# A change to a kernel

A Trainium2 kernel in raw Bass. Each change is traced through the code before it is run; then its result is given, and at the end why.

## The inputs

From the reference program:

~~~python
D_MODEL = 1024
BATCH = 1
SEQ = 256
DEPTH = 2
GRID_W = 64
CTX_LEN = 256
N_MIXERS = 3
N_MOD = 9
D_FF = 2816
MACARON_W = 0.5
NORM_EPS = 1e-6
NEG_INF = -1e9
DA_HEADS = 8
DA_HEAD_DIM = 64
DA_Q_BLOCK = 128
ROPE_BASE = 10000.0
ROPE_PAIRS = DA_HEAD_DIM // 4
NA_HEADS = 16
NA_HEAD_DIM = D_MODEL // NA_HEADS
NA_ROWS = 8
NA_COLS = 16
RW_HEAD = 64
RW_HEADS = D_MODEL // RW_HEAD
RW_DECAY_LORA = 64
RW_AAA_LORA = 64
RW_GATE_LORA = 160
RW_LN_EPS = 64e-5
RMS_EPS = 1e-6
Q_BLOCK = 128
MLA_HEADS = 4
MLA_NOPE = 64
MLA_ROPE = 32
MLA_V = 64
MLA_Q_LORA = 256
MLA_KV_LORA = 128
MLA_WIDTH = MLA_HEADS * MLA_V
ROPE_THETA = 10000.0
GDN_HEADS = 4
GDN_DK = 128
GDN_DV = 128
GDN_CONV = 4
GDN_CHUNK = 64
GDN_WIDTH = GDN_HEADS * GDN_DV
MOBA_HEADS = 4
MOBA_DH = 64
MOBA_BLOCK = 256
MOBA_TOPK = 3
MOBA_WIDTH = MOBA_HEADS * MOBA_DH
T5_BUCKETS = 32
T5_MAX_DIST = 2048
MIX_WIDTH = MLA_WIDTH + GDN_WIDTH + MOBA_WIDTH
IN_COLS = sum(IN_SIZES)
_drawn_inputs = setup_inputs
def setup_inputs(seed=0):
    out = dict(first_inputs(seed))
    for name, value in second_inputs(seed + 1).items():
        if name != "x":
            out[name + "_2"] = value
    return out
def setup_inputs(seed=0):
    import zlib
    import numpy as np
    out = dict(_drawn_inputs(seed))
    spreads = {}
    factors = {'da_subln_g': 3.15,
     'na_rpb': 5.884,
     'norm_w_2': 6.126,
     'mla_q_norm_2': 8.0,
     'mla_kv_norm_2': 8.0,
     'gdn_norm_w_2': 8.0,
     't5_table_2': 3.663,
     'final_norm_w_2': 2.808}
    for name, (base, spread) in spreads.items():
        noise = np.random.default_rng([zlib.crc32(name.encode()), seed]).standard_normal(out[name].shape)
        drawn = base * np.exp(spread * noise) if base else spread * noise
        out[name] = __import__('jax').numpy.asarray(drawn.astype(out[name].dtype))
    for name, factor in factors.items():
        out[name] = (out[name] * factor).astype(out[name].dtype)
    return out
~~~

## The kernel

This version passes the check below. Parts that the changes do not touch are left out, as marked.

~~~python
from contextlib import ExitStack, contextmanager
import numpy as np
import concourse.bass as bass
from concourse import mybir
F32 = mybir.dt.float32
F32R = mybir.dt.float32r
ALU = mybir.AluOpType
ACT = mybir.ActivationFunctionType
AX = mybir.AxisListType
P = 128
D = 1024
DC = D // P
# ... lines 13 to 118 left out
        bank = self.first + self.n % self.count
# ... lines 120 to 126 left out
        before = [t.n for t, _ in tallies]
# ... lines 128 to 139 left out
def build(nc, A, out, const, tab_dram, rows_dram):
    with ExitStack() as ctx:
# ... lines 142 to 145 left out
        banks = ctx.enter_context(nc.psum_tensor("banks", [P, 8, 512], F32))
        psum = [banks[:, b, :] for b in range(8)]
# ... lines 148 to 264 left out
        V_C, V_CC, V_NW = 96, 104, 112
# ... lines 266 to 281 left out
        ada_rows = sem("ada_rows")
# ... lines 283 to 292 left out
        sums_full = sem("sums_full")
# ... lines 294 to 306 left out
        vec_step = sem("vec_step")
# ... lines 308 to 394 left out
        def da_items():
            for h in range(8):
                for t in range(TT):
                    nk = CTX if t < CTX // P else T
                    yield dict(
                        q=[bigc[64 * j:64 * j + 64, h, t * P:t * P + P] for j in range(2)],
                        k=[bigc[64 * j:64 * j + 64, 8 + h, 0:nk] for j in range(2)], nk=nk, scale=0.125,
# ... lines 402 to 502 left out
        STAGES = ["ffn00", "da", "ffn01", "ffn10", "na", "ffn11", "hy0", "hy1"]
        run = STAGES
        ADA_STAGES = ("ffn00", "ffn01")
        FILLS = {"ffn00": 2, "da": 1, "ffn01": 2, "ffn10": 2, "na": 1}
# ... lines 507 to 571 left out
        def fill_parts(st, j):
            if st == "na":
# ... lines 574 to 582 left out
        for st in run:
# ... lines 584 to 586 left out
            elif st in ("da", "na"):
# ... lines 588 to 593 left out
        def _(sp):
# ... lines 595 to 644 left out
            for st in run:
# ... lines 646 to 655 left out
                elif st == "da":
# ... lines 657 to 662 left out
                elif st == "na":
# ... lines 664 to 721 left out
        def shape_of(st):
            return (CTX, [1]) if st in ("ffn11", "na") else (0, [0, 1])
        def triple(st, k):
            return ring3[:, 0 if k == 0 else 1 + k % 2] if st.startswith("ffn") else bigc[:, 3 * k:3 * k + 3, :]
        SUB = {"ffn00": (0, 0), "da": (0, 1), "ffn01": (0, 2), "ffn10": (1, 0), "na": (1, 1), "ffn11": (1, 2)}
        ident, flip, ones, upto = c("ident"), c("flip"), c("ones"), c("upto")
        STEPS = MLA_QK ** -0.5
        @block.tensor
        def _(pe):
# ... lines 731 to 766 left out
            def fill_mul(st, j, o, ks=range(DC)):
                parts = fill_parts(st, j)
                if j == 0 and st in ADA_STAGES:
                    if ks[0] == 0:
                        ada_landed[0] += 16 * (FC // 2 + 1)
                        pe.wait_ge(ada_half[1], ada_landed[0])
                    ada_mul(chunks_of(parts), ada_half[0], ada_landed[0], o, ks)
                    return
                if ks[0] == 0:
                    fills[j].up(16 * len(parts))
                ada_mul(chunks_of(parts), fill_in[j], fills[j].now(), o, ks)
# ... lines 778 to 808 left out
                        pe.wait_ge(sum_ready, tl["sum"].up())
                    else:
                        pe.wait_ge(sq_ready, k + 1)
                    a = normsum if k is None else sqx[:, k, :]
                    for t in range(TT):
                        ins = mm(o[:, t * P:t * P + STAT_W], a[:, t * P:t * P + P], ones[:, 0:STAT_W],
                                 start=k == 4 and t == 0, stop=k is None and t == TT - 1)
                tl["sq"].up(DC)
                ins.then_inc(small_full, 1)
            def head_mul(m):
                ada_mul(adak[HEAD_SLOT[m]], ada_in[HEAD_SLOT[m]], HEAD_VALUE[m])
            def head_together(os, u0):
                w = weights(0, DC, 256)
                late = [x[:, 1, 0:DC * 256].rearrange("p (k n) -> p k n", k=DC) for x in (wh, wl)]
                def unit(k, j):
                    return product_step(os[j], both(late if j == 2 else w, k, slice(j % 2 * P, j % 2 * P + P)),
                                        both(u2, k, slice(0, T)), k == 0, k == DC - 1)
                for k in range(DC):
                    if k == 2:
                        head_mul(2)
                    elif k == 5:
                        head_mul(4)
                    pe.wait_ge(u_ready, u0 + 2 * (k + 1))
                    ins = [unit(k, 0)]
                    if k == 2:
                        ada_turn()
                    ins += [unit(k, j) for j in range(1, 2 if k < 4 else 3)]
                    if k == 3:
                        head_mul(3)
                        pe.wait_ge(w_half, tl["half"].up())
                        unit(0, 2)
                        ada_turn()
                        for e in range(1, 4):
                            unit(e, 2)
                return ins
            def first_sums():
                pe.wait_ge(sum_ready, tl["sum"].up())
                stats([[normsum[:, 0:SEQ], normsum[:, SEQ:2 * SEQ]]], SEQ // P)
            def last_sums():
                o, n = sbank(), tl["sq"].n
                tl["sq"].up(DC)
                for k in range(DC - 2, DC):
                    pe.wait_ge(sq_ready, n + k + 1)
                    for t in range(SEQ // P):
                        a = CTX + t * P
                        ins = mm(o[:, t * P:t * P + STAT_W], yT[:, k, a:a + P], ones[:, 0:STAT_W],
                                 start=k == DC - 2 and t == 0, stop=k == DC - 1 and t == SEQ // P - 1)
                ins.then_inc(small_full, 1)
            def prenorm():
                first_sums()
                last_sums()
                pe.wait_ge(hb_free[7], HB_USES[7] // LAYERS)
                spare(psum[7], 6)
                spread(SEQ)
                spare(psum[7], 6)
            def postnorm(st, c0):
                total, last8 = triple(st, 0), triple(st, DC - 1)
                l, sub = SUB[st]
                assert gemm.n % gemm.count == 0
                def column_sums(b, src, by, first=True, last=True):
                    for t in range((T - c0) // P):
                        a = c0 + t * P
                        ins = mm(psum[b][:, t * P:t * P + STAT_W], src[:, a:a + P], by(a // CTX),
                                 start=first and t == 0, stop=last and t == (T - c0) // P - 1)
                    return ins
                def all_ones(s):
                    return ones[:, 0:STAT_W]
                def one_and_gate2(s):
                    return wide(gate2[:, s, :], HALF_W)
                def gate(s):
                    return wide(coefG[:, 3 * l + sub, DC - 1, s:s + 1], STAT_W)
                for b in range(3):
                    pe.wait_ge(gemm_free[b], gemm.n // gemm.count)
                pe.wait_ge(sum_ready, tl["sum"].up())
                column_sums(0, total[:, 0], all_ones).then_inc(sums_full, 1)
                column_sums(1, total[:, 1], all_ones)
                pe.wait_ge(sq_ready, tl["sq"].up(DC))
                column_sums(2, last8[:, 0], one_and_gate2).then_inc(sums_full, 1)
                pe.wait_ge(gemm_free[3], gemm.n // gemm.count)
                column_sums(3, total[:, 2], all_ones, True, False)
# ... lines 889 to 900 stand in the diff
                if n == 2:
                    ada_turn(turned)
                if n:
                    fill_mul(st, n - 1, o)
                else:
                    spare(psum[7], 10)
            def product3(o, parts):
                for n, (a, b, wait) in enumerate(parts):
                    if wait is not None:
                        pe.wait_ge(*wait)
                    ins = product_step(o, a, b, n == 0, n == len(parts) - 1)
                return ins
            def product_step(o, a, b, first, last):
                mm(o, a[0], b[0], start=first, stop=False)
                mm(o, a[0], b[1], start=False, stop=False)
                return mm(o, a[1], b[0], start=False, stop=last)
            def together(os, ws, rhs, waits, rhs2=None):
                for k in range(DC):
                    pe.wait_ge(u_ready, waits[k])
                    ins = [product_step(o, both(ws[j // 2], k, slice(j % 2 * P, j % 2 * P + P)), (rhs2 if j == 2 and rhs2 else rhs)(k),
                                        k == 0, k == DC - 1) for j, o in enumerate(os)]
                return ins
            def weights(s, kc, width):
                pe.wait_ge(w_lo, tl["w"].up())
                return [w[:, s, 0:kc * width].rearrange("p (k n) -> p k n", k=kc) for w in (wh, wl)]
            def by_halves():
                pe.wait_ge(w_half, tl["half"].up())
                return [x[:, 0, :].rearrange("p (k n) -> p k n", k=DC) for x in (wh, wl)], (w_lo, tl["w"].up())
            def first_weights():
                w = weights(0, DC, 256)
                pe.wait_ge(w_half, tl["half"].up())
                return [w, [x[:, 1, 0:DC * 256].rearrange("p (k n) -> p k n", k=DC) for x in (wh, wl)]]
            def both(pair, *at):
                return [x[(slice(None), *at)] for x in pair]
            u2 = (uR[:, 0], uR[:, 1])
            g2 = (gR[:, 0], gR[:, 1])
            def out_proj(src, c0, kc, ready, r0, turned):
                def blocks(first, bs=range(4)):
                    for b in bs:
                        w = weights(b % 2, kc, P)
                        product3(gbank()[:, 0:T - c0],
                                 [(both(w, k, slice(0, P)), both(src, k, slice(c0, T)),
                                   (ready, r0 + k + 1) if first and b == 0 else None)
                                  for k in range(kc)]).then_inc(gemm_full, 1)
                if turned:
                    blocks(True, range(2))
                    ada_columns()
                    blocks(True, range(2, 4))
                    blocks(False, range(2))
                    ada_turn()
                    blocks(False, range(2, 4))
                else:
                    with repeat(pe, DC // 4, (gemm, 4), (tl["w"], 4)) as i:
                        blocks(True)
            def da_heads():
                items = list(da_items())
                u0, qkv0, v0 = tl["u"].n, tl["qkv"].n, tl["v"].n
                probn0, probT0 = tl["probn"].n, tl["probT"].n
                tl["u"].up(DC * 2)
                def ga(*key):
                    slot, before, _ = GA[key]
                    if before:
                        pe.wait_ge(ga_free[slot], before)
                    return psum[slot]
                ws = first_weights()
                os = [ga("unit", n) for n in range(-8, -5)]
                for ins in together(os, ws, lambda k: both(u2, k), [u0 + 2 * (k + 1) for k in range(DC)]):
                    ins.then_inc(ga_full, 1)
                w = weights(1, DC, 256)
                pe.wait_ge(ada_rows, tl["ada"].n)
                pe.wait_ge(ada_added, tl["ada"].n - 1)
                for n in DA_STEPS:
                    g, i = da_unit(n)
                    if i is not None:
                        if n >= -5 and i in (0, 2, 4):
                            w = weights((3 * g + i // 2) % 2, DC, 256)
                        if n >= -5:
                            o = ga("unit", n)
                        if i < 4:
                            j = i % 2
# ... lines 981 to 1133 left out
            def hybrid(l):
# ... lines 1135 to 1154 left out
                def turned(o, src):
# ... lines 1156 to 1158 left out
                for tok in HY_PE:
# ... lines 1160 to 1229 left out
                    elif kind == "T":
# ... lines 1231 to 1235 left out
                        turned(take(*tok), lambda h: cvo[:, src + h, t * P:t * P + P])
# ... lines 1237 to 1252 left out
                    elif kind == "TL":
                        t = at_[0]
                        pe.wait_ge(low_ready, count(l, HY_DVE, "KK", t))
                        turned(take(*tok), lambda h: LT[:, 4 * t + h, :])
                    elif kind == "TY":
                        t = at_[0]
                        pe.wait_ge(ym_ready, count(l, HY_DVE, "TL", t))
                        turned(take(*tok), lambda h: Ym[:, 4 * t + h, :])
# ... lines 1261 to 1279 left out
                    elif kind == "TX":
                        m, t = at_
                        pe.wait_ge(x_ready, x_count(l, m, t))
                        turned(take(*tok), lambda h: Xm[:, 4 * t + h, :])
# ... lines 1284 to 1469 left out
            for st in run:
# ... lines 1471 to 1522 left out
                elif st in ("da", "na"):
                    if st == "da":
# ... lines 1525 to 1554 left out
        def _(act):
# ... lines 1556 to 1580 left out
            def fill_bank(to):
                return psum[0] if to in ("da", "na") else psum[6]
# ... lines 1583 to 1593 left out
            def scaled(l, sub, k, streams, src=None, *free):
                for s in streams:
                    a = slice(s * CTX, s * CTX + SEQ)
                    e = slice((s - streams[0]) * CTX, (s - streams[0]) * CTX + SEQ)
                    do(A_(yT[:, k, a], yT[:, k, a] if src is None else src[:, e], ACT.Copy,
                          scale=coefG[:, 3 * l + sub, k, s:s + 1]), *([*free, gy_ready] if s == streams[-1] else []))
# ... lines 1600 to 1605 left out
            def shift(l, sub, streams, ks=range(DC)):
                for k in ks:
                    act.wait_ge(n_ready, tl["n"].up())
                    for s in streams:
                        a = slice(s * CTX, s * CTX + SEQ)
                        at_ = {"scale": coefA[:, 3 * l + sub, k, s:s + 1], "bias": mod[:, l, 3 * sub * DC + k, s:s + 1]}
# ... lines 1612 to 1649 left out
            def da_heads():
# ... lines 1651 to 1654 left out
                for n in DA_STEPS:
# ... lines 1656 to 1665 left out
                    if i is not None:
                        slot, _, full = GA["unit", n]
                        if i < 4:
                            act.wait_ge(ga_full, full)
                            do(A_(bigc[:, 8 * (i // 2) + 2 * g + i % 2, :], psum[slot], ACT.Copy, scale=1.0 if i // 2 else 0.125),
# ... lines 1671 to 1700 left out
            def na_heads():
                negm0, probn0, pv0 = tl["negm"].n, tl["probn"].n, tl["pv"].n
                for m in NA_STEPS:
# ... lines 1704 to 1713 left out
                    if i is not None:
                        slot, _, full = NG["unit", m]
                        if i < 4:
# ... lines 1717 to 1719 left out
                            else:
                                a = psum[slot]
                                back = bass.AP(tensor=a.tensor, offset=a.offset + P - 1, ap=[a.ap[0], [P, SEQ // P], [-1, P]])
                                do(A_(bigc[:, 2 * g + i - 2, CTX:T].rearrange("p (t n) -> p t n", n=P), back, ACT.Copy, scale=0.125),
# ... lines 1724 to 1747 left out
            def hybrid(l):
# ... lines 1749 to 1759 left out
                for tok in HY_ACT:
# ... lines 1761 to 1769 left out
                    elif kind == "We":
# ... lines 1771 to 1776 left out
                        if 3 <= n <= 8:
                            k0 = 2 * (n - 3)
                            do(A_(convin[:, k0:k0 + 2, PAD:PAD + SEQ], o3, ACT.Copy))
                            for k in range(2):
                                a = (l * CONV + CONV - 1) * 12 + k0 + k
                                do(A_(cvo[:, k0 + k, :], o3[:, k, :], ACT.Copy, scale=vec[:, 3, a:a + 1]),
# ... lines 1783 to 1792 left out
                        elif n in (12, 13, 14):
                            do(A_({12: mbq, 13: mbk, 14: mbv}[n], o3, ACT.Copy, scale=0.125 if n == 12 else 1.0), free, we_done)
# ... lines 1795 to 1810 left out
                    elif kind == "Ge":
                        act.wait_ge(gate_in, l + 1)
                        do(A_(gs[:, 6, :], gs[:, 4, :], ACT.Exp))
                        do(A_(gs[:, 7, :].rearrange("p (a n) -> p a n", a=2), gs[:, 0:2, 0:GH], ACT.Exp, scale=-1.0))
# ... lines 1815 to 1854 left out
                    elif kind == "Mq":
                        p = at_[0]
                        o, free = product(hg_full, *tok)
                        do(A_(mq[0:MLA_QK, 2 * p:2 * p + 2, :], o[0:MLA_QK, :].rearrange("p (a n) -> p a n", a=2), ACT.Copy,
                              scale=STEPS), free, mq_ready)
# ... lines 1860 to 1946 left out
            for st in run:
                c0, streams = shape_of(st)
                if st in SUB:
# ... lines 1950 to 1952 left out
                    else:
                        shift(l, sub, [0, 1] if st == "na" else streams)
# ... lines 1955 to 2043 left out
                elif st in ("da", "na"):
                    if st == "da":
# ... lines 2046 to 2048 left out
                    for k in range(DC):
# ... lines 2050 to 2052 left out
                        if k == (5 if st == "na" else 2):
# ... lines 2054 to 2065 left out
            for t in range(2):
                do(A_(stage[:, t, 0:512], psum[FIN_BANKS[0][t]], ACT.Copy, scale=stat[:, 1, 6 + t:7 + t]), rows_act)
        @block.gpsimd
        def _(pool):
# ... lines 2070 to 2075 left out
            for st in run:
                c0, streams = shape_of(st)
                if st == "da":
                    for h in range(8):
                        root(TT)
                if st in SUB:
                    c0 = CTX if st == "na" else c0
# ... lines 2083 to 2097 left out
        def _(dve):
# ... lines 2099 to 2171 left out
            def norm(to, c0, streams, k, rs):
                if to in SUB:
                    V.tensor_tensor(yT[:, k, c0:T], hT[:, k, c0:T], rs[:, 0:T - c0], ALU.mult).then_inc(n_ready, 1)
                else:
                    scale = vec[:, 0, V_NW + int(to[2]) * DC + k:V_NW + int(to[2]) * DC + k + 1]
                    stt(yT[:, k, CTX:T], hT[:, k, CTX:T], scale, rs[:, CTX - c0:T - c0]).then_inc(n_ready, 1)
            def low(to, streams, k):
                a = slice(CTX * streams[0], T)
                if k == 1 and FILLS.get(run[run.index(to) - 1]) == 2:
# ... lines 2181 to 2184 left out
            def head_norm(to):
# ... lines 2186 to 2200 left out
                low(to, [0, 1], 0)
                plain(6)
                low(to, [0, 1], 1)
                plain(7)
                low(to, [0, 1], 2)
                low(to, [0, 1], 3)
# ... lines 2207 to 2213 left out
                for k in range(4, DC):
                    low(to, [0, 1], k)
                dve.sem_inc(free, 1)
            def first_norm(to, c0, streams, b):
                rs, free = product(small)
                for k in range(DC + 1):
                    if k < DC:
                        norm(to, c0, streams, k, rs)
                    if k:
                        low(to, streams, k - 1)
# ... lines 2224 to 2247 left out
            def residual(st, c0, streams, chunk, to):
# ... lines 2249 to 2256 left out
                    if k:
                        do(V.tensor_tensor(total[:, :, c0:T], total[:, :, c0:T], triple(st, k)[:, :, c0:T], ALU.add))
                for k in range(DC - 1):
                    chunk(k)
                    if k:
                        summed(k - 1)
                    if (k < DC - 2) if feed else (k in (1, 3)):
                        rest_next()
                    elif k == DC - 3:
                        b = tl["split"].n
                        dve.wait_ge(w_hi, tl["split"].up())
                        rest_flat(b, 0, SLOT // 2)
                    dve.wait_ge(gy_ready, tl["gy"].up())
                    do(V.tensor_tensor(triple(st, k)[:, 2, c0:T], yT[:, k, c0:T], hT[:, k, c0:T], ALU.mult))
                    if k == DC - 2:
                        summed(k)
                        dve.sem_inc(sum_ready, 1)
                    if feed and c0 and k == DC - 2:
                        b = tl["split"].n
                    elif feed and k == DC - 3:
                        b = tl["split"].n
                        if not c0:
                            dve.wait_ge(n0_tail, tl["tail"].up())
                            rest_flat(b, TAIL, SLOT)
                if feed and c0:
                    pass
                elif feed:
                    dve.wait_ge(n0_half, tl["half"].up())
                    rest_flat(b, 0, SLOT // 2)
                else:
                    rest_flat(b, SLOT // 2, SLOT, w_lo)
                chunk(DC - 1)
                do(V.tensor_tensor(triple(st, DC - 1)[:, 2, c0:T], yT[:, DC - 1, c0:T], hT[:, DC - 1, c0:T], ALU.mult), p_ready)
                tl["sq"].up(DC)
                if feed and c0:
                    dve.wait_ge(n0_half, tl["half"].up())
                    rest_flat(b, 0, SLOT // 4)
                elif feed:
                    dve.wait_ge(w_hi, tl["split"].up())
                    rest_flat(b, SLOT // 2, TAIL, w_lo)
                first, x, root = stat[:, 0, 24:24 + nt], stat[:, 0, 20:20 + nt], stat[:, 1, 0:nt]
                def summed_in(n, at_=0):
                    return psum[n][:, 0:nt * P].rearrange("p (t n) -> p t n", n=P)[:, :, at_]
                dve.wait_ge(sums_full, tl["sums"].up())
                do(V.tensor_scalar(first, summed_in(0), 1.0 / D, EPS, ALU.mult, ALU.add))
                dve.wait_ge(sums_full, tl["sums"].up())
                do(stt(stat[:, 0, 0:nt], summed_in(2), 1.0 / D, first, ALU.mult, ALU.add), var_ready)
                do(V.tensor_copy(x, summed_in(1)))
                do(V.tensor_tensor(x, x, summed_in(2, HALF_W), ALU.add))
                if feed and c0:
                    rest_flat(b, SLOT // 4, SLOT // 2)
                else:
                    dve.wait_ge(n1_half, tl["cols"].up())
                    rest_columns(b + 1, 0, ks=slice(0, DC // 2))
                dve.wait_ge(root_ready, tl["root"].up())
                two_parts(0, nt)
                dve.wait_ge(sums_full, tl["sums"].up())
                do(V.tensor_tensor(x, x, root, ALU.mult))
                do(stt(x, summed_in(3), 2.0, x, ALU.mult, ALU.add))
                do(V.tensor_tensor(x, x, root, ALU.mult))
                do(stt(x, x, 1.0 / D, stat[:, 0, old:old + nt], ALU.mult, ALU.add))
                do(V.tensor_scalar(stat[:, 0, old:old + nt], x, EPS, None, ALU.max), var_ready)
                if feed and c0:
                    dve.wait_ge(w_hi, tl["split"].up())
                    rest_flat(b, SLOT // 2, SLOT, w_lo)
                else:
                    rest_columns(b + 1, 0, w_half, ks=slice(DC // 2, DC))
                b += 1
                r, free = product(small)
                scaled, added = [], []
                def scale(k):
                    if k == DC - 1:
                        dve.wait_ge(gy_ready, tl["gy"].up())
                    V.tensor_tensor(yT[:, k, c0:T], yT[:, k, c0:T], r[:, 0:T - c0], ALU.mult).then_inc(vec_step, 1)
                    scaled.append(own.up())
                def add(k):
                    dve.wait_ge(vec_step, scaled[k])
                    V.tensor_tensor(hT[:, k, c0:T], hT[:, k, c0:T], yT[:, k, c0:T], ALU.add).then_inc(vec_step, 1)
                    added.append(own.up())
                dve.wait_ge(root_ready, tl["root"].up())
# ... lines 2337 to 2343 stand in the diff
                rs, free2 = product(small)
# ... lines 2345 to 2350 stand in the diff
                        add(k + 1)
                    if k + 2 < DC:
                        scale(k + 2)
                low(to, streams, DC - 1)
                dve.sem_inc(free, 1)
                dve.sem_inc(free2, 1)
                if FILLS.get(st) == 2:
                    ada_add(psum[1] if to in ("da", "na") else psum[7])
                dve.wait_ge(w_hi, tl["split"].up())
                rest_columns(b, 1, w_lo)
            def split_heads(k, c0):
                dve.wait_ge(uh_ready, tl["uh"].up())
                V.tensor_tensor(uR[:, 1, k, c0:T], bigc[:, k, c0:T], uR[:, 0, k, c0:T].bitcast(F32),
                                ALU.subtract).then_inc(on_ready, 1)
            obank = [0]
            def da_heads():
                items = list(da_items())
                exp0, pv0 = tl["exp"].n, tl["pv"].n
                for n in DA_STEPS:
                    g, i = da_unit(n)
                    m = n + 1
                    if 0 <= m < len(items):
                        b, nk = m % 2, items[m]["nk"]
                        dve.wait_ge(sc_full, m + 1)
                        do(V.reduce_max(negm[:, b, 1, :], banks[:, 2 + 2 * b:4 + 2 * b, 0:nk], AX.X, negate=True), negm_ready)
                    if 0 <= n < len(items):
                        b, nk = n % 2, items[n]["nk"]
                        dve.wait_ge(exp_ready, exp0 + n + 1)
                        do(V.reciprocal(rsum[:, b, 1, 1:2], rsum[:, b, 0, 1:2]))
                        do(stt(lams[:, 5:6], rsum[:, b, 1, 1:2], lams[:, 4:5], sums1[:, n:n + 1]))
                        if n >= 2:
                            dve.wait_ge(tr_full, n - 1)
                        do(stt(probn[:, b, 0:nk], prob[:, b, 1, 0:nk], lams[:, 5:6], prob[:, b, 0, 0:nk], ALU.mult, ALU.add),
                           probn_ready)
                    if n > DA_STEPS[0] and split_unit(*da_unit(n - 1)):
                        rest_next()
                    h = da_head(n, 5)
                    if h is not None:
                        slot, _, full = GA["spread", h]
                        dve.wait_ge(ga_full, full)
                        do(stt(bigc[:, h, :], bigc[:, h, :], lams[:, 6:7], psum[slot]), ga_free[slot], head_ready)
                    h = da_head(n, 2)
                    if h is not None:
                        dve.wait_ge(pv_done, pv0 + 4 * h + 4)
                        do(V.tensor_copy(bigc[:, h, :], psum[7]), o_taken, o_ready)
                    h = da_head(n, 4)
                    if h is not None:
                        dve.wait_ge(root_ready, tl["root"].up())
                        two_parts(0, TT)
                    if i is not None:
                        if i >= 4:
                            slot, _, full = GA["unit", n]
                            dve.wait_ge(ga_full, full)
                            do(V.tensor_copy(vtok[:, i - 4, g * 256:g * 256 + 256], psum[slot][:, 0:256]), ga_free[slot], v_ready)
                        j = da_rot(n)
                        if j is not None:
                            x = bigc[:, 8 * (j // 2) + 2 * g + j % 2, CTX:T]
                            dve.wait_ge(qkv_ready, 4 * g + j + 1)
                            do(V.stream_shuffle(half[:, 0, 0:SEQ], x, SWAP16))
                            do(V.tensor_tensor(half[:, 0, 0:SEQ], half[:, 0, 0:SEQ], c("sin"), ALU.mult))
                            do(V.tensor_tensor(x, x, c("cos"), ALU.mult))
                            do(V.tensor_tensor(x, x, half[:, 0, 0:SEQ], ALU.add), rope_ready)
                    if n == DA_REST:
                        rest_next()
                    h = da_head(n, 3)
                    if h is not None:
                        slot, _, full = GA["stats", h]
                        es = sums1[:, h * TT:(h + 1) * TT]
                        do(stt(es, es, EPS, es))
                        dve.wait_ge(ga_full, full)
                        do(stt(stat[:, 0, 0:TT], psum[slot][:, 0:TT], 1.0 / P, es, ALU.mult, ALU.add), ga_free[slot], var_ready)
                    for h in range(8):
                        if n == max(25 + h, 4 * h + 9):
                            split_heads(h, 0)
                    if n in DA_TURNS:
                        slot = GA["turn", n][0]
                        ada_add(psum[slot], ga_free[slot])
                tl["exp"].up(len(items))
                tl["pv"].up(len(items))
                tl["sq"].up(8)
# ... lines 2431 to 2779 left out
            for st in run:
                c0, streams = shape_of(st)
                to = run[run.index(st) + 1] if st != run[-1] else None
                if st == run[0]:
                    head_norm(st)
                if st.startswith("ffn"):
# ... lines 2786 to 2861 left out
                    residual(st, c0, streams, add, to)
                elif st in ("da", "na"):
                    if st == "da":
# ... lines 2865 to 2879 left out
                    residual(st, c0, streams, copied, to)
# ... lines 2881 to 2909 left out
~~~

## The check

Each version is built for the chip and then run in the instruction-level simulator with its race detector on. The run must end, and the outputs must be finite and agree with the reference within bounds. A version can fail by a data race, a semaphore race, a deadlock, NaN or inf, wrong values, a read of memory that it has not written, or a refusal by the build. The simulator fills memory that was never written with NaN and refuses most reads of bytes that still belong to an earlier tile. The race detector takes semaphore waits and drains, with what follows from them, as order. Queue order serves between TensorE's matmuls and transposes, except in the row-tile case below; on another engine it does not order a compute instruction's write after an earlier compute instruction's read, whatever the distance. It also counts as data races, when nothing orders them, two engines on one PSUM bank and 32-partition quadrant, reads included; two matmuls from different row tiles of one tiling mode into one bank and quadrant; and two Pool instructions in which different Q7 cores both read or both write the same 16 partitions, the cores being counted from each operand's start partition. A wait on an engine's compute instruction covers its earlier compute instructions. Most reads of SBUF or PSUM bytes last written under another tensor's name are refused, padding included.

## Change 1, to the kernel above

~~~diff
--- before.py
+++ after.py
@@ -889,12 +889,14 @@
                 pe.wait_ge(p_ready, tl["p"].up())
                 column_sums(3, last8[:, 2], gate, False, True).then_inc(sums_full, 1)
                 to, n = run[run.index(st) + 1], FILLS.get(st, 0)
-                if n < 2:
+                o, turned = (psum[0], psum[1]) if to in ("da", "na") else (psum[6], psum[7])
+                if n == 2:
+                    fill_mul(st, 0, o, range(3))
+                else:
                     spare(psum[7], 4)
                 spread(T - c0)
-                o, turned = (psum[0], psum[1]) if to in ("da", "na") else (psum[6], psum[7])
                 if n == 2:
-                    fill_mul(st, 0, o)
+                    fill_mul(st, 0, o, range(3, DC))
                 else:
                     spare(psum[7], 8)
                 spread(T - c0)
@@ -2337,7 +2339,6 @@
                 two_parts(old, nt)
                 scale(0)
                 add(0)
-                scale(1)
                 if feed and c0:
                     dve.wait_ge(n1_half, tl["cols"].up())
                     rest_columns(b, 0, w_half)
@@ -2345,6 +2346,8 @@
                 for k in range(DC):
                     dve.wait_ge(vec_step, added[k])
                     norm(to, c0, streams, k, rs)
+                    if not k:
+                        scale(1)
                     if k:
                         low(to, streams, k - 1)
                     if k + 1 < DC:
~~~

### Trace

1. Hunk by hunk.
 - PE `postnorm`, first part: the choice of `o, turned` moves above the first `spread(T - c0)`. For n == 2, `fill_mul(st, 0, o, range(3))` is issued before that spread. The `spare(psum[7], 4)` for n < 2 stays.
 - PE `postnorm`, second part: the fill after the first spread now covers `range(3, DC)`. It touches psum[0] or psum[6], `ada_half`, `fill_in`, `ada_landed` and `fills`.
 - DVE `residual`: `scale(1)` leaves its place after `add(0)`.
 - DVE `residual`: `scale(1)` comes back after `norm(…, 0, rs)` in trip k = 0. It touches yT chunk 1, the spread bank r and `vec_step`.

2. Split counts. FILLS gives 2 for ffn00, ffn01 and ffn10. With ks = range(3), `ks[0] == 0` holds, so `ada_landed[0]` or `fills[j].up` advances once. With ks = range(3, 8), `ks[0]` is 3, so nothing advances and the same `ada_landed[0]` or `fills[j].now()` is passed. The k values are 0,1,2 then 3..7, each once. The counts match the one-call form.

3. Which bank does the early part write? After ffn00, `to` is "da", so o = psum[0]. After ffn01, `to` is "ffn10", so o = psum[6]. After ffn10, `to` is "na", so o = psum[0]. The ACT helper `fill_bank` agrees: `psum[0] if to in ("da", "na") else psum[6]`.

4. Who else holds psum[0] then? In `postnorm`, `column_sums(0, total[:, 0], all_ones).then_inc(sums_full, 1)` writes it: for ffn00, c0 = 0, T = 512 and four t, at columns 0, 128, 256 and 384. The reader is DVE: after `dve.wait_ge(sums_full, tl["sums"].up())` comes `do(V.tensor_scalar(first, summed_in(0), 1.0 / D, EPS, ALU.mult, ALU.add))`, and `summed_in(0)` is psum[0] over all 128 partitions.

5. Does a PE wait between the sums and the early fill cover that read? In order, PE passes `sum_ready`, `sq_ready`, `gemm_free[3]` and `p_ready`, then issues the fill.
 - `sum_ready` comes from DVE at k == DC - 2, before the read.
 - `p_ready` comes from the product of chunk DC - 1. That instruction precedes `dve.wait_ge(sums_full, …)` in DVE's program, so it says nothing about the later read.
 - `gemm_free[3]` has the value `gemm.n // gemm.count`, set by the stage's gemm evacuations, again before the sums.
 - `sq_ready` counts the DC squares, the last of which feeds column_sums(2), and none of them waits for the read.
 None is held until `summed_in(0)` is read.

6. Could the fill's own waits order it? `ada_half[1]` at `ada_landed[0]` (a multiple of 16) in ffn00, and the `fill_in[0]` value in ffn10, speak of landed operand data. The body of `ada_mul` is left out; the arguments passed to it are the chunks, a semaphore of landed data, a value, o and ks, with none for the statistics reader.

7. What closed this before? The full fill followed the first `spread(T - c0)`. DVE runs the psum[0] read, the `var_ready` increment, the wait on `root_ready`, then `two_parts(0, nt)`, whose result the spread carries. The body of `spread` is left out, but its operand exists only after `two_parts(0, nt)`, hence after the read. The early three chunks have lost that order.

8. Concrete schedule in ffn00: PE finishes column_sums(3) and goes straight on to chunk 0 of the fill into psum[0]. DVE has just passed chunk 7 and `rest_flat(b, SLOT // 2, TAIL, w_lo)`, and may only then wait on `sums_full` and read psum[0]. The fill can overwrite the sums, or meet the read on the same bank and quadrants. The Trainium skill's PSUM page says that TensorE writing and VectorE reading one bank × quadrant at once is a collision, not arbitrated, and asks for semaphore guarding by bank.

9. psum[1] and psum[2]: `turned` is written only by `ada_turn` after both spreads, and psum[2] is not touched by the fill. After ffn01, psum[6] holds no column sums, so this hazard is absent there. An accumulation group open in o across the spread is harmless if the spread's bank differs; the `sbank` lines are left out.

10. DVE move. Trip 0: wait `added[0]`, norm(0), scale(1) appends `scaled[1]`, then `add(1)` waits for it, then scale(2). Trip 1 waits `added[1]`. Trip 6 runs add(7), and scale(7) was issued in trip 5. No list index is missing. Bank r stays held until `dve.sem_inc(free, 1)` after the loop, so the later read is covered. The second spread depends on the second `var_ready`, not on scale(1), so no cycle arises from it.

11. Weighing: the DVE move and the counts hold. The early fill into psum[0] in ffn00 (again in ffn10) has no order against DVE's `summed_in(0)`, and a detector working from waits should report this on any schedule. Wrong values could follow from it but would be met later. The forecast is a data race on PSUM bank 0, first in ffn00; the remaining doubt is an unseen wait inside `ada_mul`.

Verdict before the run: it fails with a data race (chance of passing: 7 in 100).

### Result

The version failed with a data race.

~~~text
PsumBankConflict: PSUM bank conflict (core 0): PE WRITE(banks) and the earlier DVE READ(banks) both use PSUM bank 0, partitions 0-31, and nothing orders them: the earlier instruction is DVE instruction #353 and engine PE is only synchronized with DVE instructions through #351.
Prior Instruction I-16834 : DVE TensorScalarPtr wait:S[sums_full]>=1 out=[dt.float32@stat_set+24:[[64, 128], [1, 4]]] in=[dt.float32@banks_set:[[4096, 128], [128, 4]], 0.0009765625, 0.000001] op0=AluOpType.mult reverse0=False op1=AluOpType.add reverse1=False apply_transpose=False is_tensor_scalar_addr=False is_scalar_tensor_tensor=False is_tensor_tensor_scan=False negate_second_output=False  update:S[vec_step]++1
Current Instruction I-2113 :  PE Matmult wait:S[ada_rows]>=16 out=[dt.float32@banks_set:[[4096, 32], [1, 128]]] in=[dt.float32@ada_buf_set+768:[[4864, 128], [1, 128]], dt.float32@silu_c_set:[[256, 128], [1, 32]]] start_tensor_calc=True stop_tensor_calc=False tile_size=(128, 32) tile_position=(0, 0) 
~~~

## Trying a fix

Steps 4 to 8 found this fault: PE's I-2113 is the early fill writing bank 0, DVE's #353 is `summed_in(0)`, and PE knows DVE only through #351. A repair needs a signal after that read, awaited before the first `fill_mul`; moving banks would rest on left-out allocations.

~~~diff
--- before.py
+++ after.py
@@ -292,4 +292,5 @@
         n1_half = sem("n1_half")
         sums_full = sem("sums_full")
+        sums_taken = sem("sums_taken")
         gm_ready = sem("gm_ready")
         gh_ready = sem("gh_ready")
@@ -892,4 +893,5 @@
                 o, turned = (psum[0], psum[1]) if to in ("da", "na") else (psum[6], psum[7])
                 if n == 2:
+                    pe.wait_ge(sums_taken, list(SUB).index(st) + 1)
                     fill_mul(st, 0, o, range(3))
                 else:
@@ -2301,5 +2303,5 @@
                     return psum[n][:, 0:nt * P].rearrange("p (t n) -> p t n", n=P)[:, :, at_]
                 dve.wait_ge(sums_full, tl["sums"].up())
-                do(V.tensor_scalar(first, summed_in(0), 1.0 / D, EPS, ALU.mult, ALU.add))
+                do(V.tensor_scalar(first, summed_in(0), 1.0 / D, EPS, ALU.mult, ALU.add), sums_taken)
                 dve.wait_ge(sums_full, tl["sums"].up())
                 do(stt(stat[:, 0, 0:nt], summed_in(2), 1.0 / D, first, ALU.mult, ALU.add), var_ready)
~~~

DVE raises `sums_taken` once per residual, and `SUB` lists the stages in run order, so the waits are for 1, 3 and 4. The read needs only sums already issued by PE, so no cycle is visible. The early fill stays before the spread. Remaining risks are the left-out semaphore budget, the body of `ada_mul` with split chunks, the spread's bank, and a hidden conflict on bank 6 after ffn01; the signal itself looks sound. Chance of passing: 82 in 100.

The patched version passed the check.

The pass confirms that one `sums_taken` raise per residual, awaited as 1, 3 and 4, gives the missing order; it was not run on a chip. The patch cures the fault and keeps the whole change, giving up only overlap of the early chunks with the read and with what DVE does before it. After ffn01 the wait is more than bank 0 needs, since the fill writes psum[6].

## Why change 1 failed

The rule comes from the check and the PSUM page: two engines on one bank and quadrant need order, which the chip does not arbitrate. Before the change the whole fill stood behind `spread(T - c0)`, whose data follow the read through `var_ready`, `root_ready` and `two_parts(0, nt)`; the wait inside `spread` is not printed. A fill that comes first also overwrites unread sums. A chip would be exposed too (not run).

The trace in hindsight. The forecast was right, by the real cause. Step 5 decided it; steps 4 and 7 gave the reader and the lost order.

Step 8 speaks of quadrants; the message names one, partitions 0-31. Whether other matmuls of the fill write further quadrants rests on the left-out body of `ada_mul`.

Steps 6 and 7 rested on the unseen bodies of `ada_mul` and `spread`. The failing run settles that `ada_mul` holds no saving wait. Step 8's `rest_flat` branch rested on the unprinted `feed`. Steps 2 and 10 cleared the split counts and the `scale(1)` move, and the patched version passes with both. The repeat after ffn10 is likely but was not seen: the failing run reported one conflict.

To carry over. When PE work is hoisted above a step that waited on another engine's result, find the other engine's last access to the bank and quadrants it writes, here a read, and check that a remaining wait covers that very access, not just the products issued before it.
